# A change to a kernel

A Trainium2 kernel in Tile. Each change is traced through the code before it is run; then its result is given, and at the end why.

## The inputs

From the reference program:

~~~python
D_MODEL = 1024
BATCH = 1
SEQ = 1024
DEPTH = 1
N_MIXERS = 2
FNET_GROUPS = 8
FNET_GROUP_DIM = D_MODEL // FNET_GROUPS
DIFF_HEADS = 8
DK = D_MODEL // (2 * DIFF_HEADS)
DV = 2 * DK
QK_WIDTH = DIFF_HEADS * 2 * DK
V_WIDTH = DIFF_HEADS * DV
Q_BLOCK = 128
ALIBI_MAX_BIAS = 8.0
D_FF = 2816
CONV_WIDTH = 3
LN_EPS = 1e-5
ALPHA = (2.0 * DEPTH) ** 0.25
BETA = (8.0 * DEPTH) ** -0.25
kernel_name = "hybrid_fnet_diffattn_encoder"
_drawn_inputs = setup_inputs
def setup_inputs(seed: int = 0) -> dict:
    key = jax.random.key(seed)
    keys = iter(jax.random.split(key, 64))
    def nrm(shape, scale):
        return jax.random.normal(next(keys), shape, jnp.float32) * scale
    def gain(n):
        return 1.0 + nrm((n,), 0.02)
    d = {}
    d["x"] = nrm((BATCH, SEQ, D_MODEL), 1.0)
    d["c"] = nrm((BATCH, D_MODEL), 1.0)
    def ada(prefix):
        d[prefix + "ada_w"] = nrm((D_MODEL, 6 * D_MODEL), 0.5 * D_MODEL ** -0.5)
        d[prefix + "ada_b"] = nrm((6 * D_MODEL,), 0.01)
    def ln(name):
        d[name + "_g"] = gain(D_MODEL)
        d[name + "_b"] = nrm((D_MODEL,), 0.01)
    def ffn(prefix):
        d[prefix + "ffn_w_up"] = nrm((D_MODEL, 2 * D_FF), BETA * D_MODEL ** -0.5)
        d[prefix + "ffn_conv_w"] = nrm((CONV_WIDTH, 2 * D_FF), CONV_WIDTH ** -0.5)
        d[prefix + "ffn_conv_b"] = nrm((2 * D_FF,), 0.01)
        d[prefix + "ffn_w_down"] = nrm((D_FF, D_MODEL), BETA * D_FF ** -0.5)
    ada("l0_")
    d["l0_fnet_w_out"] = nrm((D_MODEL, D_MODEL), BETA * D_MODEL ** -0.5)
    ln("l0_ln_mix")
    ffn("l0_")
    ln("l0_ln_ffn")
    ada("l1_")
    w_qk = nrm((D_MODEL, 2 * QK_WIDTH), D_MODEL ** -0.5)
    w_v = nrm((D_MODEL, V_WIDTH), BETA * D_MODEL ** -0.5)
    d["l1_attn_w_in"] = jnp.concatenate([w_qk, w_v], axis=1)
    d["l1_attn_lambda_q1"] = nrm((DK,), 0.1)
    d["l1_attn_lambda_k1"] = nrm((DK,), 0.1)
    d["l1_attn_lambda_q2"] = nrm((DK,), 0.1)
    d["l1_attn_lambda_k2"] = nrm((DK,), 0.1)
    d["l1_attn_subln_g"] = gain(DV)
    d["l1_attn_w_out"] = nrm((V_WIDTH, D_MODEL), BETA * V_WIDTH ** -0.5)
    ln("l1_ln_mix")
    ffn("l1_")
    ln("l1_ln_ffn")
    return d
def setup_inputs(seed=0):
    import zlib
    import numpy as np
    out = dict(_drawn_inputs(seed))
    spreads = {}
    factors = {'l0_ada_b': 8.0,
     'l0_ln_mix_g': 7.338,
     'l0_ln_mix_b': 14.852,
     'l0_ffn_conv_b': 64.0,
     'l0_ln_ffn_g': 8.004,
     'l0_ln_ffn_b': 16.336,
     'l0_ffn_w_up': 3.813,
     'l0_ffn_conv_w': 3.782,
     'l0_ffn_w_down': 3.751}
    for name, (base, spread) in spreads.items():
        noise = np.random.default_rng([zlib.crc32(name.encode()), seed]).standard_normal(out[name].shape)
        drawn = base * np.exp(spread * noise) if base else spread * noise
        out[name] = __import__('jax').numpy.asarray(drawn.astype(out[name].dtype))
    for name, factor in factors.items():
        out[name] = (out[name] * factor).astype(out[name].dtype)
    return out
~~~

## The kernel

This version passes the check below. Parts that the changes do not touch are left out, as marked.

~~~python
import math
from contextlib import ExitStack, nullcontext
import concourse.bass as bass
import concourse.tile as tile
from concourse import mybir
from concourse._compat import with_exitstack
F32 = mybir.dt.float32
F32R = mybir.dt.float32r
AF = mybir.ActivationFunctionType
ALU = mybir.AluOpType
MS = bass.MemoryType
S = 1024
D = 1024
F = 2816
NB = F // 128
KT = D // 128
ALPHA = 2.0 ** 0.25
EPS = 1e-5
HALF_DC = 0.5 * S / math.sqrt(S * 128.0)
ON_POOL = frozenset((
    "ve2",
))
IN_NAMES = (
# ... lines 24 to 27 left out
def encoder_layer(ctx: ExitStack, tc: tile.TileContext, I, out: bass.AP):
    nc = tc.nc
    act, dve, pool, pe, sp = nc.scalar, nc.vector, nc.gpsimd, nc.tensor, nc.sync
    cp = ctx.enter_context(tc.tile_pool(name="cp", bufs=1))
    sm = ctx.enter_context(tc.tile_pool(name="sm", bufs=6))
    big = ctx.enter_context(tc.tile_pool(name="big", bufs=1))
    dram = ctx.enter_context(tc.tile_pool(name="dram", bufs=1, space=MS.DRAM))
    def slot(i, shape, dt, name):
        return big.tile([128] + list(shape), dt, tag=f"s{i}", name=name)
    x1d = dram.tile([S, D], F32, name="x1d")
    gd = dram.tile([NB, 128, S], F32, name="gd")
    def split(hi, lo, src, eng=None):
        act.activation(hi, src, AF.Copy)
        (eng or dve).tensor_tensor(lo, src, hi, ALU.subtract)
    def E(name):
        return pool if name in ON_POOL else dve
    mhalf = cp.tile([128, 1], F32, name="mhalf")
    pool.memset(mhalf, -0.5)
    ccol = cp.tile([128, KT], F32, name="ccol")
# ... lines 47 to 50 left out
    def c1_load(n):
        while len(stage_c1) < n:
            i = len(stage_c1)
            r = slot(36 + i, [2, 512], F32, f"c1raw{i}")
            sp.dma_start(r, I["dft_seq"][i])
            stage_c1.append(r)
    for pr in pairs:
        for t in pr[::-1]:
# ... lines 59 to 61 left out
    sel = cp.tile([128, 4, 128], F32, tag="sel", name="sel")
# ... lines 63 to 65 left out
    ca = cp.tile([128, KT], F32, name="ca")
    act.activation(ca, ccol, AF.Silu)
    cb = cp.tile([128, KT, 32], F32, name="cb")
    dve.tensor_copy(cb, ca.unsqueeze(2).broadcast_to([128, KT, 32]))
    ps = ctx.enter_context(tc.tile_pool(name="ps", bufs=1, space=MS.PSUM))
    def bank(i, name, shape=(512,)):
        return ps.tile([128] + list(shape), F32, tag=f"b{i}", name=name)
    n_x = [5]
    def xbank(name):
        n_x[0] += 1
        return bank(n_x[0] % 8, name)
    mod_r = {}
    n_aw = [0]
    AW = {1: (31, 32, 33, 34, 35, 47), 2: (31, 32, 33, 44), 0: (31, 32, 33, 44), 3: (31, 32, 33, 44),
          4: (31, 32, 33, 4, 5), 5: (31, 32, 28, 29)}
    def ada_load(sec, part=0, parts=1):
        n = 1024 // parts
        abt = cp.tile([128, 256], F32, tag="abt", bufs=2, name=f"abt{sec}_{part}")
# ... lines 84 to 86 left out
        for i in range(KT // parts):
            sl = AW[sec]
            w = slot(sl[(i if sec in (4, 5) else n_aw[0]) % len(sl)], [parts, n], F32, f"aw{sec}_{part}_{i}")
            n_aw[0] += 1
            rows = I["ada_w"][128 * parts * i : 128 * parts * (i + 1), c0 : c0 + n]
# ... lines 92 to 95 left out
    adab = cp.tile([128, 6, 8], F32, name="adab")
    sp.dma_start(adab, I["ada_bc"].rearrange("s p k -> p s k"))
    def ada_mm(sec, loaded, col=None, bk=7, plus=0.0, c0=0, kts=range(KT)):
# ... lines 99 to 101 left out
        pm = pms[sec]
        for kt in kts:
            for g in range(4):
                pe.matmul(pm[32 * g : 32 * g + 32, :], cb[:, kt, :], ws[kt][:, q * g : q * g + q],
                          start=(kt == 0), stop=(kt == KT - 1), tile_position=(0, 32 * g))
        if kts[-1] != KT - 1:
            return
# ... lines 109 to 121 left out
    def row_bcast(sec, dst, get_bank, scale=1.0):
        for h in range(2):
            pb = get_bank(f"bc{sec}_{h}")
            for q in range(2):
                pe.matmul(pb[:, 256 * q : 256 * q + 256], sel[:, 2 * h + q, :], mod_r[sec], start=True, stop=True)
            act.activation(dst[:, 512 * h : 512 * h + 512], pb, AF.Copy, scale=scale)
    SH1, SC1, G1, SH2, SC2, G2 = range(6)
    ident = cp.tile([128, 128], F32, name="ident")
    sp.dma_start(ident, I["ident"])
    sc1 = cp.tile([128, 8], F32, name="sc1")
    for part in range(2):
        ada_mm(SC1, ada_load(SC1, part, 2), sc1[:, 4 * part : 4 * part + 4], plus=1.0, c0=4 * part)
    sh1 = cp.tile([128, 8], F32, name="sh1")
    dch = slot(45, [512], F32, "dch")
    sp.dma_start(dch, I["dft_ch"])
    altc = cp.tile([128, 1], F32, name="altc")
    sp.dma_start(altc, I["alt"])
    nym = cp.tile([128, 8], F32, name="nym")
# ... lines 140 to 143 left out
    for t in range(4):
# ... lines 145 to 147 left out
        else:
            pr = [slot(8 + 2 * t + i, [D], F32R, f"b{i}{t}") for i in range(2)]
            pr = [{c: v[:, c : c + 512] for c in (0, 512)} for v in pr]
        bh.append(pr[0])
        bl.append(pr[1])
    eh = [[slot(16 + 4 * t + 2 * q, [D], F32R, f"eh{q}{t}") for t in range(2)] for q in range(2)]
    el = [[slot(17 + 4 * t + 2 * q, [D], F32R, f"el{q}{t}") for t in range(2)] for q in range(2)]
    n_f = [2]
    def fold_split(name, a, b, op, h, l, cs):
        if h is None:
            E(f"f{name}_{cs.start}").tensor_tensor(l, a[:, cs], b[:, cs], op)
            return
        v = slot(39 + n_f[0] % 5, [512], F32, f"f{name}_{cs.start}")
        n_f[0] += 1
        E(f"f{name}_{cs.start}").tensor_tensor(v, a[:, cs], b[:, cs], op)
        split(h, l, v, E(f"l{name}_{cs.start}"))
    def c1_split():
        for i in range(3):
            h = slot(25 + 2 * i, [2, 512], F32R, f"c1h{i}")
            l = slot(26 + 2 * i, [2, 512], F32R, f"c1l{i}")
            split(h, l, stage_c1[i], E(f"c1l{i}"))
            c1h.append(h)
            c1l.append(l)
    c1h, c1l = [], []
    for t, t4 in pairs:
        ve = sm.tile([128, 2], F32, tag="ve2", name=f"vea{t}")
        mu = sm.tile([128, 2], F32, tag="mu2", name=f"mua{t}")
        if t in (0, 2):
            junk = slot(46, [D], F32, f"junk{t}")
            su = sm.tile([128, 2], F32, tag="su2", name=f"sua{t}")
# ... lines 178 to 184 left out
        for i, tt in todo:
            st = sm.tile([128, 2, 6], F32, tag="st", name=f"sta{tt}")
            for q in range(2):
                dve.bn_stats(st[:, q, :], xt[tt][:, 512 * q : 512 * q + 512])
            mv = sm.tile([128, 2], F32, tag="mv", name=f"mva{tt}")
# ... lines 190 to 192 left out
        rs = sm.tile([128, 2], F32, tag="rs2", name=f"rsa{t}")
        pool.tensor_tensor(rs, ve, mhalf.broadcast_to([128, 2]), ALU.pow)
        nb = sm.tile([128, 2], F32, tag="nb2", name=f"nba{t}")
# ... lines 196 to 202 left out
    for c0 in (0, 512):
        cs = slice(c0, c0 + 512)
        for t, t4 in pairs:
            fold_split(f"b{t}", xt[t], xt[t4], ALU.subtract, bh[t].get(c0), bl[t].get(c0, bw.get(t)), cs)
        for t, t4 in pairs:
            E(f"s{t}_{c0}").tensor_tensor(xt[t][:, cs], xt[t][:, cs], xt[t4][:, cs], ALU.add)
        for p in (0, 1):
            for q, op in ((0, ALU.add), (1, ALU.subtract)):
                fold_split(f"e{q}{p}", xt[p], xt[p + 2], op, eh[q][p][:, cs], el[q][p][:, cs], cs)
    split(dch_h, dch_l, dch, E("dchl"))
    pool.memset(nyt.bitcast(F32), 0.0)
    for r in (0, 32, 64):
# ... lines 215 to 217 left out
    def w_prep(gp):
        a = slot(w_slots[gp][0], [D], F32, f"wa{gp}")
        b = slot((38, 42)[gp % 2], [D], F32, f"wb{gp}")
        e = slot(w_slots[gp][1], [D], F32, f"we{gp}")
        sp.dma_start(a, I["w_ab"][0, :, gp, :])
        sp.dma_start(b, I["w_ab"][1, :, gp, :])
        pool.tensor_tensor(e, a, b, ALU.add)
        pool.tensor_tensor(a, a, b, ALU.subtract)
        w_raw[gp] = (e, a)
    g1 = slot(7, [D], F32, "g1")
# ... lines 228 to 231 left out
    zn = cp.tile([128, 128], F32R, name="zn")
    pool.memset(zn.bitcast(F32), 0.0)
    dcs = cp.tile([128, 8, 2], F32, name="dcs")
    u5 = cp.tile([128, 2, 8, 2], F32R, name="u5")
    pN = bank(6, "pN")
    n_o = [0]
    def hl3(ps_ap, hi_l, lo_l, hi_r, lo_r, first, last):
        pe.matmul(ps_ap, hi_l, hi_r, start=first, stop=False)
        pe.matmul(ps_ap, hi_l, lo_r, start=False, stop=False)
        pe.matmul(ps_ap, lo_l, hi_r, start=False, stop=last)
    def obank(name):
        n_o[0] += 1
        return bank(n_o[0] % 4, name)
    def mm_odd(c):
        c0 = c // 4 * 512
        cs = slice(128 * c - c0, 128 * c - c0 + 128)
        po = obank(f"po{c}")
        for i, t in enumerate((0, 2, 1, 3)):
            if c0 not in bh[t]:
                pe.matmul(po, bw[t][:, cs], stage_c1[t // 2][:, t % 2, :], start=(i == 0), stop=(i == 3))
                continue
            hl3(po, bh[t][c0][:, cs], bl[t][c0][:, cs], c1h[t // 2][:, t % 2, :], c1l[t // 2][:, t % 2, :], i == 0, i == 3)
        return po
    def mm_even(c):
        cs = slice(128 * c, 128 * c + 128)
        pv = obank(f"pe{c}")
        for q in range(2):
            fs = slice(256 * q, 256 * q + 256)
            for t in range(2):
                hl3(pv[:, fs], eh[q][t][:, cs], el[q][t][:, cs], c1h[2][:, t, fs], c1l[2][:, t, fs], t == 0, t == 1)
        return pv
    def odd(u):
        return u.rearrange("p (h i r) -> p h i r", h=2, r=2)[:, :, :, 1]
    def even(u):
        return u.rearrange("p (h i r) -> p r h i", h=2, r=4)[:, 0:4:2]
    uv = {}
    LOOK = 2
    pos_ = {c: mm_odd(c) for c in range(LOOK)}
    for c in range(8):
# ... lines 271 to 277 left out
        act.activation(odd(uh), po_v, AF.Identity, scale=sc)
        dve.scalar_tensor_tensor(odd(ul), po_v, sc, odd(uh), ALU.mult, ALU.subtract)
        last_u = act.activation(even(uh), pv_v, AF.Identity, scale=sc)
        dve.scalar_tensor_tensor(even(ul), pv_v, sc, even(uh), ALU.mult, ALU.subtract)
        dve.tensor_scalar(dcs[:, c, :], pv[:, 0:256:128], sc, None, ALU.mult)
        uv[c] = (uh, ul)
# ... lines 284 to 292 left out
        for dst, base, rng in ((pp, 0, slice(0, 512)), (pq, 256, slice(512, 1024))):
            for e in range(2):
                uh, ul = uv[2 * gp + e]
                ls = slice(base + 128 * e, base + 128 * e + 128)
                hl3(dst, dch_h[:, ls], dch_l[:, ls], uh[:, rng], ul[:, rng], e == 0, e == 1)
        P_t[gp] = slot(36 + gp, [2, 512], F32R, f"P{gp}")
        Q_t[gp] = slot(40 + gp, [2, 512], F32R, f"Q{gp}")
        split(P_t[gp][:, 0, :], P_t[gp][:, 1, :], pp)
        pool.memset(Q_t[gp][:, :, 0:1].bitcast(F32), 0.0)
        split(Q_t[gp][:, 0, 1:512], Q_t[gp][:, 1, 1:512], pq[:, 1:512])
        if c == 1:
            row_bcast(G1, g1, lambda n: bank(4 + int(n[-1]), n), 1.0 / ALPHA)
            for gp in range(4):
                for w in w_raw[gp]:
                    dve.tensor_tensor(w, w, g1, ALU.mult)
        if c == 1:
            ada_mm(SH1, ada_load(SH1), sh1)
            shpm = cp.tile([128, 8, 2], F32, name="shpm")
            for k, sgn in ((0, 1.0), (1, -1.0)):
                dve.tensor_scalar(shpm[:, :, k], sh1, sgn * HALF_DC, None, ALU.mult)
        if c == 3:
            sh2 = cp.tile([128, 8], F32, name="sh2")
            ada_mm(SH2, ada_load(SH2), sh2)
        if c == 5:
            sc2 = cp.tile([128, 8], F32, name="sc2")
            ada_mm(SC2, ada_load(SC2), sc2, plus=1.0)
    alt = cp.tile([128, 128], F32R, name="alt")
    act.activation(alt, altc.broadcast_to([128, 128]), AF.Copy)
    W = {}
    for gp in range(4):
        for k, w in enumerate(w_raw[gp]):
            h = slot(8 + 4 * gp + 2 * k, [D], F32R, f"wh{gp}_{k}")
            l = slot(9 + 4 * gp + 2 * k, [D], F32R, f"wl{gp}_{k}")
            with tc.issue_after(last_u.ins) if gp >= 2 else nullcontext():
                split(h, l, w)
            W[gp, k] = (h, l)
    zt = slot(34, [2, 4, 128], F32R, "zt")
# ... lines 330 to 336 left out
    act.activation(wn, wr, AF.Copy)
    dve.tensor_tensor(wn[32:40], wr[32:40], wn[32:40], ALU.subtract)
    dve.tensor_tensor(dcs, dcs, shpm, ALU.add)
    split(u5[:, 0], u5[:, 1], dcs)
    p5 = bank(4, "p5", (4, 2))
    for e in range(2):
        ls = slice(128 * e, 128 * e + 128)
        hl3(p5, dch_h[:, ls], dch_l[:, ls], u5[:, 0, e::2, :], u5[:, 1, e::2, :], e == 0, e == 1)
    split(zt[:, 0, :, 0], zt[:, 1, :, 0], p5[:, :, 1])
    for gp in range(4):
        split(P_t[gp][:, 0, 0:1], P_t[gp][:, 1, 0:1], p5[:, gp, 0:1])
    p8 = bank(5, "p8", (8, 2))
    for k in range(2):
        pe.matmul(p8, alt, u5[:, k], start=(k == 0), stop=(k == 1))
    nyk = slot(44, [512], F32R, "nyk")
    act.activation(nyk[:, 1:512], pN[:, 1:512], AF.Copy)
    dve.tensor_tensor(nyk[64:72, 1:512], pN[64:72, 1:512], nyk[64:72, 1:512], ALU.subtract)
    for k, dst in ((0, nyk[:, 0:1]), (1, zn[:, 0:1])):
        n5 = cp.tile([128, 1], F32, name=f"n5_{k}")
        n5j = cp.tile([128, 8], F32, name=f"n5j_{k}")
        dve.scalar_tensor_tensor(n5j, p8[:, :, k], 1.0, nym, ALU.mult, ALU.mult, accum_out=n5)
        act.activation(dst, n5, AF.Copy)
        dve.tensor_tensor(dst[64:72], n5[64:72], dst[64:72], ALU.subtract)
    mixg = slot(47, [D], F32, "mixg")
    sp.dma_start(mixg, I["mix_g"])
# ... lines 362 to 364 left out
    def inv_std(ss, name, eps=EPS):
        ve = sm.tile([128, 1], F32, tag="ve", name=f"ve_{name}")
        dve.tensor_scalar(ve, ss, 1.0 / D, eps, ALU.mult, ALU.add)
        rs = sm.tile([128, 1], F32, tag="rs", name=f"rs_{name}")
        pool.tensor_tensor(rs, ve, mhalf, ALU.pow)
        return rs
    TILES = (1, 2, 0, 3)
    mix, hs_ = {}, {}
    def mix_mm(n_t, h, between=None):
        t = TILES[n_t]
        ts_ = slice(128 * t, 128 * t + 128)
        if h == 0:
            xr = []
            for m, src in ((0, I["x"]), (1, I["xm"])):
                v = slot(25 + (2 * n_t + m) % 3, [D], F32, f"xr{t}_{m}")
                sp.dma_start(v, src[ts_, :])
                xr.append(v)
            s_ = [slot((30, 33, 28, 29)[(2 * n_t + m) % 4], [D], F32, f"s{t}_{m}") for m in range(2)]
            mix[n_t] = xr, s_, [sm.tile([128, 2], F32, tag=f"sum{m}", name=f"sum{t}_{m}") for m in range(2)], {}
# ... lines 384 to 387 left out
        def a_mm(gp):
            hl3(pa, P_t[gp][:, 0, ts_], P_t[gp][:, 1, ts_], W[gp, 0][0][:, hs], W[gp, 0][1][:, hs], gp == 0, False)
        def b_mm(gp):
            hl3(pb, Q_t[gp][:, 0, ts_], Q_t[gp][:, 1, ts_], W[gp, 1][0][:, hs], W[gp, 1][1][:, hs],
                gp == 0, gp == 3 and t > 0)
        if (n_t, h) == (3, 1):
# ... lines 394 to 398 left out
        for gp in range(4):
            a_mm(gp)
        if between:
            between()
        for gp in range(4):
            b_mm(gp)
        pe.matmul(pa, nyk[:, ts_], wn[:, hs], start=False, stop=True)
        if t == 0:
            for gp in range(4):
                hl3(pb, zt[:, 0, gp, :], zt[:, 1, gp, :], W[gp, 0][0][:, hs], W[gp, 0][1][:, hs], False, False)
            pe.matmul(pb, zn, wn[:, hs], start=False, stop=True)
    def mix_ev(n_t, h):
        xr, s_, sums, banks = mix[n_t]
        pa, pb = banks[h]
        hs = slice(512 * h, 512 * h + 512)
        for m in range(2):
            dve.tensor_tensor(xr[m][:, hs], xr[m][:, hs], pa, ALU.add)
        for m in range(2):
            dve.scalar_tensor_tensor(s_[m][:, hs], pb, (-1.0, 1.0)[m], xr[m][:, hs], ALU.mult, ALU.add,
                                     accum_out=sums[m][:, h : h + 1])
    def mix_norm(n_t):
        t = TILES[n_t]
        xr, s_, sums, _ = mix[n_t]
        for m in range(2):
            nm = f"m{t}_{m}"
            x1 = s_[m]
            nmu = sm.tile([128, 1], F32, tag="nmu", name=f"nmu{nm}")
            dve.tensor_scalar(nmu, sums[m][:, 0:1], sums[m][:, 1:2], -1.0 / D, ALU.add, ALU.mult)
            ss = sm.tile([128, 1], F32, tag="ss", name=f"ss{nm}")
            act.activation(xr[m], x1, AF.Square, bias=nmu, accum_out=ss)
            rs = inv_std(ss, nm, EPS / ALPHA**2)
            sx = sm.tile([128, 1], F32, tag="sx", name=f"sx{nm}")
            dve.scalar_tensor_tensor(x1, x1, nmu, mixg, ALU.add, ALU.mult)
            dve.scalar_tensor_tensor(x1, x1, rs, mixb, ALU.mult, ALU.add, accum_out=sx)
            sp.dma_start(x1d[512 * m + 128 * t : 512 * m + 128 * t + 128, :], x1)
            nmu2 = sm.tile([128, 1], F32, tag="nmu2", name=f"nmv{nm}")
            dve.tensor_scalar(nmu2, sx, -1.0 / D, None, ALU.mult)
            hh = slot((35, (48, 48, 34, 34)[n_t])[m], [D], F32, f"h{nm}")
            ss2 = sm.tile([128, 1], F32, tag="ss2", name=f"st{nm}")
            act.activation(hh, x1, AF.Square, bias=nmu2, accum_out=ss2)
            rs2 = inv_std(ss2, "h" + nm)
            nb = sm.tile([128, 1], F32, tag="nb", name=f"nb{nm}")
            pool.tensor_tensor(nb, nmu2, rs2, ALU.mult)
            if n_t < 3 or m:
                pool.tensor_scalar(hh, x1, rs2, nb, ALU.mult, ALU.add)
            else:
                act.activation(hh, x1, AF.Identity, scale=rs2, bias=nb)
            hs_[n_t, m] = hh
    def mix_tr(n_t, m, qs=(0, 1)):
        t = TILES[n_t]
        ts_ = slice(128 * t, 128 * t + 128)
        hh, nm = hs_[n_t, m], f"m{t}_{m}"
        for q in qs:
            pt = bank(6 + q, f"tr{nm}_{q}", (4, 128))
            for b in range(4):
                k = 4 * q + b
                pe.transpose(pt[:, b, :], hh[:, 128 * k : 128 * k + 128], ident)
            for b in range(4):
                k = 4 * q + b
                if m == 0:
                    parts = [(h2t[k][:, ts_], pt[:, b, :])]
                elif t == 0:
                    parts = [(h2t[k][:, 512:513], pt[:, b, 0:1]), (h2t[k][:, 897:1024][:, ::-1], pt[:, b, 1:128])]
                else:
                    parts = [(h2t[k][:, 897 - 128 * t : 1025 - 128 * t][:, ::-1], pt[:, b, :])]
                for dst, src in parts:
                    if n_t < 2 or (n_t == 2 and m == 0) or b % 2:
                        act.activation(dst, src, AF.Identity, scale=sc2[:, k : k + 1], bias=sh2[:, k : k + 1])
                    else:
                        dve.tensor_scalar(dst, src, sc2[:, k : k + 1], sh2[:, k : k + 1], ALU.mult, ALU.add)
    raws = {}
    def up_load(j):
        sl = {0: (24, 27), 1: (40, 41)}.get(j, (27, 30) if j % 2 else (28, 29))
        raws[j] = []
        for q in range(2):
            r = slot(sl[q], [4, 256], F32, f"wu{j}_{q}")
            sp.dma_start(r, I["w_up"][j, q])
            raws[j].append(r)
    def plain_w(j, slots, vs=(0, 1)):
        res = {}
        for kh in range(2):
            for v in vs:
                o = slot(slots[2 * kh + v], [2, 4, 128], F32R, f"a{j}_{kh}{v}")
                src = raws[j][kh][:, :, 128 * v : 128 * v + 128]
                act.activation(o[:, 0], src, AF.Copy)
                E(f"a{j}").tensor_tensor(o[:, 1], src, o[:, 0], ALU.subtract)
                for q in range(4):
                    res[4 * kh + q, v] = (o[:, 0, q, :], o[:, 1, q, :])
        return res
    def ends(a):
        return a.rearrange("p (a b) -> p a b", b=128)[:, 0::7]
    GRP = (lambda a: a[:, 128:384], lambda a: a[:, 641:897], ends, lambda a: a[:, 384:642])
    front = ExitStack()
    front.enter_context(tc.manual_schedule(engines={mybir.EngineType.PE}))
    l_g2 = ada_load(G2)
    for n_t in range(4):
        if n_t < 2:
            mix_mm(n_t, 0, lambda: ada_mm(G2, l_g2, kts=range(4 * n_t, 4 * n_t + 4)))
        else:
            mix_mm(n_t, 0, lambda: mix_tr(n_t - 2, 0))
        mix_ev(n_t, 0)
        if n_t == 3:
            break
        mix_mm(n_t, 1, (lambda: mix_tr(0, 1)) if n_t == 2 else None)
        mix_ev(n_t, 1)
        mix_norm(n_t)
        if n_t == 2:
            up_load(0)
    a0 = plain_w(0, (31, 45, 32, 44), (0,))
    mix_mm(3, 1)
    T_slots = list(range(8, 24)) + list(range(36, 44)) + [35, 44, 25, 26]
    B = {(kh, ph): [h2t[4 * kh + q][:, 512 * ph : 512 * ph + 512] for q in range(4)] for kh in range(2) for ph in range(2)}
    Hh = [slot(T_slots[2 * k], [S], F32R, f"Hh{k}") for k in range(KT)]
    Hl = [slot(T_slots[2 * k + 1], [S], F32R, f"Hl{k}") for k in range(KT)]
    ops = {}
    def h_split(gi):
        parts = (slice(0, 128), slice(897, 1024)) if gi == 2 else ((128, 384), (641, 897), None, (384, 642))[gi]
        for g in parts if gi == 2 else (slice(*parts),):
            for k in range(KT):
                split(Hh[k][:, g], Hl[k][:, g], h2t[k][:, g], dve)
    mix_tr(1, 1)
    h_split(0)
    a0.update(plain_w(0, (31, 45, 32, 44), (1,)))
    mix_ev(3, 1)
    up_load(1)
    mix_norm(3)
    def quarter(kh, ph):
        r = slice(512 * ph, 512 * ph + 512)
        return [Hh[4 * kh + q][:, r] for q in range(4)], [Hl[4 * kh + q][:, r] for q in range(4)]
    for kh in range(2):
        ops[f"B{kh + 1}1"], ops[f"B{kh + 1}2"] = quarter(kh, 0), quarter(kh, 1)
    def t_op(name, n, pieces):
        hi, lo = [], []
        for i in range(2):
            h = slot(T_slots[16 + 4 * n + 2 * i], [2, 512], F32R, f"T{name}h{i}")
            l = slot(T_slots[17 + 4 * n + 2 * i], [2, 512], F32R, f"T{name}l{i}")
            for q in range(2):
                split(h[:, q, :], l[:, q, :], pieces[2 * i + q])
                hi.append(h[:, q, :])
                lo.append(l[:, q, :])
        ops[name] = (hi, lo)
    def comb(name, x, y, op, sl):
        out_ = []
        for i in range(2):
            v = slot(sl + i, [2, 512], F32, f"{name}_{i}") if sl is not None else None
            for q in range(2):
                o = x[2 * i + q] if v is None else v[:, q, :]
                E(name).tensor_tensor(o, x[2 * i + q], y[2 * i + q], op)
                out_.append(o)
        return out_
    cw = cp.tile([128, NB, 2, 4], F32, name="cw")
    sp.dma_start(cw, I["cw"])
    def plain_mm(acc, w, v, g):
        for k in range(KT):
            hl3(acc, *w[k, v], g(Hh[k]), g(Hl[k]), k == 0, k == KT - 1)
    def gated(j, u_v, u_g):
        tv = []
        for v, u in ((0, u_v), (1, u_g)):
            tt = slot(3 + (2 * j + v) % 3, [S], F32, f"t{j}_{v}")
            w = cw[:, j, v, :]
            act.activation(tt, u, AF.Identity, scale=w[:, 1:2], bias=w[:, 3:4])
            dve.scalar_tensor_tensor(tt[:, 1:S], u[:, 0 : S - 1], w[:, 0:1], tt[:, 1:S], ALU.mult, ALU.add)
            dve.scalar_tensor_tensor(tt[:, 0 : S - 1], u[:, 1:S], w[:, 2:3], tt[:, 0 : S - 1], ALU.mult, ALU.add)
            tv.append(tt)
        act.activation(tv[1], tv[1], AF.Gelu)
        gg = u_g
        dve.scalar_tensor_tensor(gg[:, 0:512], tv[0][:, 0:512], -1.0, tv[1][:, 0:512], ALU.mult, ALU.mult)
        dve.tensor_tensor(gg[:, 512:513], tv[0][:, 512:513], tv[1][:, 512:513], ALU.mult)
        dve.tensor_tensor(gg[:, 513:1024][:, ::-1], tv[0][:, 513:1024], tv[1][:, 513:1024], ALU.mult)
        pool.dma_start(gd[j], gg)
    uf = [[slot(i, [S], F32, f"u{j}_{v}") for v, i in enumerate(sl)] for j, sl in enumerate(((48, 27), (24, 33)))]
    n_f1 = [0]
    first_w = {0: a0}
    def first_mm(j, gi):
        g = GRP[gi]
        for v in range(2):
            dst = g(uf[j][v])
            acc = bank((4, 5, 0, 1, 2, 3)[n_f1[0] % 6], f"x{j}_{gi}{v}", tuple(dst.shape[1:]))
            n_f1[0] += 1
            plain_mm(acc, first_w[j], v, g)
            act.activation(dst, acc, AF.Copy)
    first_mm(0, 0)
    h_split(1)
    mix_tr(2, 0)
    first_w[1] = plain_w(1, (36, 37, 38, 39))
    first_mm(0, 1)
    first_mm(1, 0)
    mix_tr(2, 1)
    h_split(2)
    first_mm(1, 1)
    mix_tr(3, 0)
    first_mm(0, 2)
    mix_tr(3, 1)
    first_mm(1, 2)
    h_split(3)
    first_mm(0, 3)
    T1 = comb("T1", B[0, 1], B[0, 0], ALU.subtract, 25)
    T2 = comb("T2", B[1, 1], T1, ALU.subtract, 46)
    t_op("T2", 1, T2)
    T3 = comb("T3", B[1, 1], B[0, 1], ALU.subtract, 34)
    T4 = comb("T4", T2, B[1, 0], ALU.subtract, None)
    first_mm(1, 3)
    front.close()
    t_op("T1", 0, T1)
    ops["T3"] = ops["B12"]
    for q in range(4):
        split(ops["T3"][0][q], ops["T3"][1][q], T3[q])
    t_op("T4", 2, T4)
    A_slots = [33, 45, 48, 34, 24, 47, 46]
    A_first = {2: [45, 30, 45, 34, 45, 47, 46], 3: [34, 45, 48, 34, 45, 47, 46]}
    for j in range(2, NB):
        up_load(j)
        raw = raws[j]
        A11, A21 = raw[0][:, :, 0:128], raw[0][:, :, 128:256]
        A12, A22 = raw[1][:, :, 0:128], raw[1][:, :, 128:256]
        S12 = slot(31, [2, 4, 128], F32, f"S12_{j}")
        S34 = slot(32, [2, 4, 128], F32, f"S34_{j}")
        S1, S2, S3, S4 = S12[:, 0], S12[:, 1], S34[:, 0], S34[:, 1]
        pool.tensor_tensor(S1, A21, A22, ALU.add)
        pool.tensor_tensor(S2, S1, A11, ALU.subtract)
        pool.tensor_tensor(S3, A11, A21, ALU.subtract)
        pool.tensor_tensor(S4, A12, S2, ALU.subtract)
        def product(n, a, tname):
            o = slot(A_first.get(j, A_slots)[n], [2, 4, 128], F32R, f"a{j}_{n}")
            split(o[:, 0], o[:, 1], a)
            acc = xbank(f"x{j}_{n}")
            th, tl = ops[tname]
            for kt in range(4):
                hl3(acc, o[:, 0, kt, :], o[:, 1, kt, :], th[kt], tl[kt], kt == 0, kt == 3)
            return acc
        if j == NB - 1:
            g2 = slot(29, [D], F32, "g2")
            row_bcast(G2, g2, xbank)
        p12 = slot(6, [2, 512], F32, f"p12_{j}")
        u34 = slot(7, [2, 512], F32, f"u34_{j}")
        p1, u2, u3, u4 = p12[:, 0], p12[:, 1], u34[:, 0], u34[:, 1]
        uv_ = slot((2 * j) % 3, [S], F32, f"uv{j}")
        ug_ = slot((2 * j + 1) % 3, [S], F32, f"ug{j}")
        x = product(0, A11, "B11")
        act.activation(p1, x, AF.Copy)
        x = product(1, S2, "T2")
        dve.tensor_tensor(u2, x, p1, ALU.add)
        x = product(2, A12, "B21")
        dve.tensor_tensor(uv_[:, 0:512], x, p1, ALU.add)
        x5 = product(3, S1, "T1")
        dve.tensor_tensor(u4, x5, u2, ALU.add)
        if j < 4:
            gated(j - 2, *uf[j - 2])
        x = product(4, S3, "T3")
        dve.tensor_tensor(u3, x, u2, ALU.add)
        dve.tensor_tensor(ug_[:, 512:], x5, u3, ALU.add)
        x = product(5, S4, "B22")
        dve.tensor_tensor(uv_[:, 512:], x, u4, ALU.add)
        x = product(6, A22, "T4")
        dve.tensor_tensor(ug_[:, 0:512], u3, x, ALU.subtract)
        gated(j, uv_, ug_)
    NK = NB // 2
    PAIRS = [(k, min(2, NK - k)) for k in range(0, NK, 2)]
    NP = len(PAIRS)
    by_end = T_slots[20:24] + T_slots[16:20] + T_slots[:16]
    bq = {kn: by_end[6 * n : 6 * n + 6] for n, kn in enumerate(((0, 0), (1, 0), (0, 1), (1, 1)))}
    Bq = {}
    n_g = [0]
    raw_g, Sg = {}, {}
    def w_load(kh, nh, i, slots=None):
        k, n = PAIRS[i]
        w = slot((slots or bq[kh, nh])[i], [n, 512], F32, f"wd{kh}{nh}_{k}{'r' if slots else ''}")
        r0 = 128 * (NK * kh + k)
        sp.dma_start(w, I["w_down"][r0 : r0 + 128 * n, 512 * nh : 512 * nh + 512].rearrange("(k p) n -> p k n", p=128))
        Bq[kh, nh, i] = w
    def g_load(mh, kh, i, dst=None):
        k, n = PAIRS[i]
        n_g[0] += dst is None
        g = dst if dst is not None else slot((33, 34, 47, 48)[n_g[0] % 4 - 1], [n, 512], F32, f"gr{n_g[0]}")
        k0 = NK * kh + k
        sp.dma_start(g, gd[k0 : k0 + n, :, 512 * mh : 512 * mh + 512].rearrange("k p c -> p k c"))
        return g
    def sub(eng, d, x, y):
        eng.tensor_tensor(d, x, y, ALU.subtract)
        return d
    def block(i, of, name):
        return slot(bq[of][i], [PAIRS[i][1], 512], F32, f"{name}{i}")
    W_OF = {1: (0, 0), 2: (1, 0), 5: (0, 1), 6: (1, 1)}
    def load_w(p, i):
        if p in W_OF:
            w_load(*W_OF[p], i)
    def load_g(p, i):
        if p == 1:
            raw_g[p, i] = g_load(0, 0, i)
        elif p == 2:
            raw_g[p, i] = g_load(0, 1, i, block(i, (1, 1), "gA12_"))
        elif p == 5:
            Sg[i] = g_load(1, 0, i, block(i, (1, 0), "Sg"))
            raw_g[p, i] = g_load(1, 1, i)
        elif p == 7:
            raw_g[p, i] = g_load(0, 0, i)
        elif p == 4:
            raw_g[p, i] = g_load(1, 1, i, block(i, (1, 0), "gA22_"))
    ADDED = {6: (0, 0), 3: (0, 1), 7: (1, 0)}
    def add_block(p, i):
        if p not in ADDED:
            return
        mh, kh = ADDED[p]
        k, n = PAIRS[i]
        k0 = NK * kh + k
        pool.dma_start(raw_g[p, i] if p == 7 else Sg[i],
                       gd[k0 : k0 + n, :, 512 * mh : 512 * mh + 512].rearrange("k p c -> p k c"), accum_op=ALU.add)
    def comb_w(p, i):
        B = {(kh, nh): Bq.get((kh, nh, i)) for kh in range(2) for nh in range(2)}
        if p in (1, 2):
            return B[p - 1, 0]
        if p == 3:
            return B[1, 1]
        if p == 7:
            return B[0, 0]
        if p == 4:
            return B[0, 1]
        d, x, y = {5: ((0, 1), (0, 1), (0, 0)), 6: ((0, 1), (0, 1), (1, 1))}[p]
        dve.tensor_tensor(B[d], B[x], B[y], ALU.subtract)
        return B[d]
    def add_w(p, i):
        if p == 7:
            pool.dma_start(Bq[0, 0, i], Bq[0, 1, i], accum_op=ALU.add)
        elif p == 4:
            k, n = PAIRS[i]
            r0 = 128 * (NK + k)
            pool.dma_start(Bq[0, 1, i], I["w_down"][r0 : r0 + 128 * n, 0:512].rearrange("(k p) n -> p k n", p=128),
                           accum_op=ALU.add)
    def comb_g(p, i):
        r = raw_g.pop((p, i), None)
        if p == 5:
            dve.tensor_tensor(Sg[i], Sg[i], r, ALU.add)
        return Sg[i] if p in (5, 6, 3) else r
    fin = bq[0, 0] + bq[1, 1]
    n_op = [0]
    def operands(p, i, ab):
        res = []
        single = PAIRS[i][1] == 1 and p not in (7, 4)
        k = n_op[0] % 2
        n_op[0] += PAIRS[i][1] == 2 and not (p == 4 and i < 3)
        for side in range(2):
            hs, ls = (((28, 31), (32, 24)), ((45, 46), (27, 30)))[side]
            h_s, l_s = hs[k], ls[k]
            if p == 4:
                if i in (0, 1, 2, 5):
                    h_s, l_s = fin[2 * (i % 5) + side], fin[6 + 2 * (i % 5) + side]
            if single:
                hl = slot((25, 26)[side], [2, 512], F32R, f"d{p}_{side}s{i}")
                h, l = hl[:, 0:1], hl[:, 1:2]
            else:
                h = slot(h_s, [PAIRS[i][1], 512], F32R, f"d{p}_{side}h{i}")
                l = slot(l_s, [PAIRS[i][1], 512], F32R, f"d{p}_{side}l{i}")
            split(h, l, ab[side], E(f"lo{p}_{i}_{side}"))
            res += [h, l]
        return res
    L, R = slice(0, 512), slice(512, 1024)
    C = [[slot(c, [D], F32, f"C{hf}_{m}") for m, c in enumerate(sl)] for hf, sl in enumerate(((0, 1, 4, 5), (2, 6, 7, 3)))]
    xr = {}
    def xu_load(m, h):
        v = slot((35, 44)[m % 2], [512], F32, f"xu{m}_{h}")
        sp.dma_start(v, x1d[128 * m : 128 * m + 128, 512 * h : 512 * h + 512])
        xr[0, m, h] = v
    def x_load(half, m):
        xr[half, m] = slot((35, 44, 47, 48)[m], [D], F32, f"xf{half}_{m}")
        r0 = 512 * half + 128 * m
        sp.dma_start(xr[half, m], x1d[r0 : r0 + 128, :])
    def store(half, m):
        r0 = 512 * half + 128 * m
        (pool, sp)[half].dma_start(out[r0 : r0 + 128, :], C[half][m])
    def evac(p, m, x):
        c0, c1 = C[0][m], C[1][m]
        nm = f"f{p}{m}"
        if p == 1:
            act.activation(c1[:, L], x, AF.Copy, scale=-1.0)
        elif p == 2:
            dve.tensor_tensor(c0[:, L], c1[:, L], x, ALU.subtract)
        elif p == 5:
            act.activation(c1[:, R], x, AF.Copy)
        elif p == 6:
            dve.tensor_tensor(c1[:, L], c1[:, L], x, ALU.subtract)
            dve.tensor_tensor(c1[:, R], c1[:, R], c1[:, L], ALU.add)
        elif p == 3:
            dve.tensor_tensor(c0[:, R], c1[:, R], x, ALU.subtract)
        elif p == 7:
            dve.tensor_tensor(c1[:, R], c1[:, R], x, ALU.add)
            dve.tensor_tensor(c1[:, L], c1[:, L], x, ALU.add)
        else:
            st = st1[m]
            t = slot((33, 34)[m % 2], [512], F32, f"pg{m}")
            n = 512 // x_parts(m)
            rs = sm.tile([128, 1], F32, tag="rs", name=f"rs{nm}")
            if m in sq_rows:
                dve.tensor_tensor(t, x[0], g2[:, L], ALU.mult)
                dve.scalar_tensor_tensor(c1[:, L], t, 1.0, c1[:, L], ALU.mult, ALU.add, accum_out=st[:, 0:1])
                nmu = sm.tile([128, 1], F32, tag="nmu", name=f"nmu{nm}")
                dve.tensor_scalar(nmu, st[:, 0:1], st[:, 1:2], -1.0 / D, ALU.add, ALU.mult)
                ss = sm.tile([128, 1], F32, tag="ss", name=f"ss{nm}")
                junk = cp.tile([128, D], mybir.dt.bfloat16, tag="sel", name=f"junk{nm}")
                act.activation(junk, c1, AF.Square, bias=nmu, accum_out=ss)
                ve = sm.tile([128, 1], F32, tag="ve", name=f"ve{nm}")
                dve.tensor_scalar(ve, ss, 1.0 / D, EPS, ALU.mult, ALU.add)
                pool.tensor_tensor(rs, ve, mhalf, ALU.pow)
            else:
                for k in range(0, 512, n):
                    dve.tensor_tensor(t[:, k : k + n], x[k // n], g2[:, k : k + n], ALU.mult)
                    dve.tensor_tensor(c1[:, k : k + n], c1[:, k : k + n], t[:, k : k + n], ALU.add)
                    dve.bn_stats(st[:, k // n, :], c1[:, k : k + n])
                mv = sm.tile([128, 2], F32, tag="mv", name=f"mv{nm}")
                dve.bn_aggr(mv, st)
                ve = sm.tile([128, 1], F32, tag="ve", name=f"ve{nm}")
                dve.tensor_scalar(ve, mv[:, 1:2], EPS, None, ALU.add)
                pool.tensor_tensor(rs, ve, mhalf, ALU.pow)
                nmu = sm.tile([128, 1], F32, tag="nmu", name=f"nmu{nm}")
                dve.tensor_scalar(nmu, mv[:, 0:1], -1.0, None, ALU.mult)
            nd = D
            lo, hi = slice(0, nd), slice(nd, D)
            if nd < D:
                nb = sm.tile([128, 1], F32, tag="nb", name=f"nb{nm}")
                E(f"nbt{m}").tensor_tensor(nb, nmu, rs, ALU.mult)
                act.activation(c1[:, hi], c1[:, hi], AF.Identity, scale=rs, bias=nb)
                E(f"ng{m}").tensor_tensor(c1[:, hi], c1[:, hi], ffg[:, hi], ALU.mult)
                E(f"nf{m}").tensor_tensor(c1[:, hi], c1[:, hi], ffb[:, hi], ALU.add)
            if nd:
                dve.scalar_tensor_tensor(c1[:, lo], c1[:, lo], nmu, ffg[:, lo], ALU.add, ALU.mult)
                dve.scalar_tensor_tensor(c1[:, lo], c1[:, lo], rs, ffb[:, lo], ALU.mult, ALU.add)
            store(1, m)
    sq_rows = (0, 1, 2)
    def x_parts(m):
        return 2 if m in (3,) else 1
    sums = [cp.tile([128, 2], F32, name=f"sumu{m}") for m in range(4)]
    def upper_half(m, h):
        c0, hs = C[0][m][:, 512 * h : 512 * h + 512], slice(512 * h, 512 * h + 512)
        E(f"uh{h}").tensor_tensor(c0, c0, g2[:, hs], ALU.mult)
        dve.scalar_tensor_tensor(c0, xr[0, m, h], ALPHA, c0, ALU.mult, ALU.add, accum_out=sums[m][:, h : h + 1])
    def upper(m):
        nmu = sm.tile([128, 1], F32, tag="nmu", name=f"nmufu{m}")
        dve.tensor_scalar(nmu, sums[m][:, 0:1], sums[m][:, 1:2], -1.0 / D, ALU.add, ALU.mult)
        normed(0, m, nmu)
    def normed(half, m, nmu):
        c, nm = C[half][m], f"fn{half}{m}"
        ss = sm.tile([128, 1], F32, tag="ss", name=f"ss{nm}")
        junk = cp.tile([128, D], mybir.dt.bfloat16, tag="sel", name=f"junk{nm}")
        act.activation(junk, c, AF.Square, bias=nmu, accum_out=ss)
        rs = inv_std(ss, nm)
        nb = sm.tile([128, 1], F32, tag="nb", name=f"nb{nm}")
        E(f"unb{m}").tensor_tensor(nb, nmu, rs, ALU.mult)
        act.activation(c, c, AF.Identity, scale=rs, bias=nb)
        E(f"ug{m}").tensor_tensor(c, c, ffg, ALU.mult)
        E(f"ub{m}").tensor_tensor(c, c, ffb, ALU.add)
        store(half, m)
    st1 = []
    def lower(m):
# ... lines 851 to 855 left out
        if m in sq_rows:
            st = sm.tile([128, 2], F32, tag=f"stl{m}", bufs=1, name=f"stl{m}")
            dve.scalar_tensor_tensor(c1[:, R], xr[1, m][:, R], ALPHA, c1[:, R], ALU.mult, ALU.add, accum_out=st[:, 1:2])
            st1.append(st)
            return
        dve.scalar_tensor_tensor(c1[:, R], xr[1, m][:, R], ALPHA, c1[:, R], ALU.mult, ALU.add)
        st = sm.tile([128, D // n, 6], F32, tag=f"stl{m}", bufs=1, name=f"stl{m}")
        for k in range(512, D, n):
            dve.bn_stats(st[:, k // n, :], c1[:, k : k + n])
        st1.append(st)
    order = (1, 2, 5, 6, 3, 7, 4)
    steps = [(p, i) for p in order for i in range(NP)]
    ready, early, opnd, loaded, added, added_w, prepared, split_n = {}, {}, {}, 0, 0, 0, 0, 0
    TAIL = {3: 2, 7: 2, 4: 4}
    acc, late = None, []
    XL = {(7, 5): (1, 0), (4, 0): (1, 1), (4, 1): (1, 2), (4, 2): (1, 3)}
    UL = {**{(6, i): (i - 1, 0) for i in range(1, 5)}, **{((7, i) if i else (3, 5)): (i, 1) for i in range(4)}}
    U0 = {(6, i + 1): i - 1 for i in range(1, 5)}
    U1 = {(7, i + 1): i for i in range(4)}
    ctx.enter_context(tc.manual_schedule(engines={mybir.EngineType.SP, mybir.EngineType.Pool}))
    for n, (p, i) in enumerate(steps):
        while loaded < min(len(steps), n + 7):
            p_, i_ = steps[loaded]
            if p_ != 5:
# ... lines 880 to 883 left out
            loaded += 1
        while added < min(len(steps), n + 5):
            add_block(*steps[added])
            added += 1
        while added_w < min(len(steps), n + 9):
            add_w(*steps[added_w])
            added_w += 1
        if 5 <= n < 5 + NP:
            early[5, n - 5] = comb_w(5, n - 5)
        while prepared < min(len(steps), n + 3):
            st_ = steps[prepared]
            ready[st_] = comb_g(*st_), early.pop(st_) if st_ in early else comb_w(*st_)
# ... lines 896 to 902 left out
        if i == 0:
            acc = [[xbank(f"o{p}_{m}{c}")[:, : 512 // n] for c in range(n)]
                   for m, n in enumerate(x_parts(m) if p == 4 else 1 for m in range(4))]
            late = []
# ... lines 907 to 911 left out
        if p == 4 and 0 <= i - 1 < 4:
            lower(i - 1)
        while split_n < min(len(steps), n + 2):
            opnd[steps[split_n]] = operands(*steps[split_n], ready.pop(steps[split_n]))
            split_n += 1
        late.append((PAIRS[i], opnd.pop((p, i))))
        if (p, i) in U1:
            upper_half(U1[p, i], 1)
            upper(U1[p, i])
        tail = TAIL.get(p, 0)
        if i < NP - max(tail, 1):
            todo, final = [late.pop()], False
# ... lines 924 to 927 left out
        for m in range(4):
            ms = slice(128 * m, 128 * m + 128)
            w = 512 // len(acc[m])
            for c, a in enumerate(acc[m]):
                cs = slice(w * c, w * c + w)
                for (k, kn), (gh, gl, wh, wl) in todo:
                    for q in range(kn):
                        hl3(a, gh[:, q, ms], gl[:, q, ms], wh[:, q, cs], wl[:, q, cs], k + q == 0, k + q == NK - 1)
            if final:
                evac(p, m, acc[m] if p == 4 else acc[m][0])
def _constants():
    import numpy as np
    scale = 1.0 / math.sqrt(S * 128.0)
    n = np.arange(S // 2)[:, None]
    def cs(k, f):
        return f(2.0 * np.pi * ((n * k[None, :]) % S) / S) * scale
# ... lines 944 to 976 left out
def _order():
    return list(range(513)) + list(range(1023, 512, -1))
def arrange(i):
    import numpy as np
    def rows(v):
        return np.ascontiguousarray(np.broadcast_to(v, (128, v.shape[0])))
# ... lines 983 to 1010 left out
def kernel(**inputs):
# ... lines 1012 to 1017 left out
    aps = {
        k: nc.dram_tensor(f"in_{k}_dram", a.shape, mybir.dt.from_np(a.dtype), kind="ExternalInput").ap()
        for k, a in arrays.items()
    }
    out = nc.dram_tensor("out_0_dram", (S, D), F32, kind="ExternalOutput").ap()
# ... lines 1023 to 1027 left out
~~~

## The check

Each version is built for the chip and then run in the instruction-level simulator with its race detector on. The run must end, and the outputs must be finite and agree with the reference within bounds. A version can fail by a data race, a semaphore race, a deadlock, NaN or inf, wrong values, a read of memory that it has not written, or a refusal by the build. The simulator fills memory that was never written with NaN and refuses most reads of bytes that still belong to an earlier tile. Tile gives a tile its slot at its first write; tiles of one tag take their slots in the order in which the code first writes them, while other ready work may be reordered; a deadlock over slots is found when the kernel is built. The race detector takes semaphore waits and drains, with what follows from them, as order. Queue order serves between TensorE's matmuls and transposes, except in the row-tile case below; on another engine it does not order a compute instruction's write after an earlier compute instruction's read, whatever the distance. It also counts as data races, when nothing orders them, two engines on one PSUM bank and 32-partition quadrant, reads included; two matmuls from different row tiles of one tiling mode into one bank and quadrant; and two Pool instructions in which different Q7 cores both read or both write the same 16 partitions, the cores being counted from each operand's start partition. A wait on an engine's compute instruction covers its earlier compute instructions. Most reads of SBUF or PSUM bytes last written under another tensor's name are refused, padding included.

## Change 1, to the kernel above

~~~diff
--- before.py
+++ after.py
@@ -589,21 +589,24 @@
     mix_tr(3, 0)
     first_mm(0, 2)
     mix_tr(3, 1)
+    front.enter_context(tc.manual_schedule(engines={mybir.EngineType.DVE, mybir.EngineType.Activation}))
+    h_split(3)
     first_mm(1, 2)
-    h_split(3)
-    first_mm(0, 3)
     T1 = comb("T1", B[0, 1], B[0, 0], ALU.subtract, 25)
     T2 = comb("T2", B[1, 1], T1, ALU.subtract, 46)
+    first_mm(0, 3)
     t_op("T2", 1, T2)
     T3 = comb("T3", B[1, 1], B[0, 1], ALU.subtract, 34)
     T4 = comb("T4", T2, B[1, 0], ALU.subtract, None)
-    first_mm(1, 3)
-    front.close()
-    t_op("T1", 0, T1)
     ops["T3"] = ops["B12"]
-    for q in range(4):
-        split(ops["T3"][0][q], ops["T3"][1][q], T3[q])
-    t_op("T4", 2, T4)
+    def t3_split(qs):
+        for q in qs:
+            split(ops["T3"][0][q], ops["T3"][1][q], T3[q])
+    between = {
+        (2, 0): lambda: t_op("T1", 0, T1),
+        (2, 1): lambda: t3_split(range(4)),
+        (2, 2): lambda: t_op("T4", 2, T4),
+    }
     A_slots = [33, 45, 48, 34, 24, 47, 46]
     A_first = {2: [45, 30, 45, 34, 45, 47, 46], 3: [34, 45, 48, 34, 45, 47, 46]}
     for j in range(2, NB):
@@ -618,14 +621,27 @@
         pool.tensor_tensor(S2, S1, A11, ALU.subtract)
         pool.tensor_tensor(S3, A11, A21, ALU.subtract)
         pool.tensor_tensor(S4, A12, S2, ALU.subtract)
-        def product(n, a, tname):
-            o = slot(A_first.get(j, A_slots)[n], [2, 4, 128], F32R, f"a{j}_{n}")
-            split(o[:, 0], o[:, 1], a)
+        a_of = (A11, S2, A12, S1, S3, S4, A22)
+        o_of = []
+        def a_split(upto):
+            while len(o_of) < min(upto, 7):
+                n = len(o_of)
+                o = slot(A_first.get(j, A_slots)[n], [2, 4, 128], F32R, f"a{j}_{n}")
+                split(o[:, 0], o[:, 1], a_of[n])
+                o_of.append(o)
+        def product(n, tname):
+            a_split(n + 1)
             acc = xbank(f"x{j}_{n}")
+            if j == 2:
+                a_split(n + 3)
+                between.get((j, n), lambda: None)()
             th, tl = ops[tname]
             for kt in range(4):
-                hl3(acc, o[:, 0, kt, :], o[:, 1, kt, :], th[kt], tl[kt], kt == 0, kt == 3)
+                hl3(acc, o_of[n][:, 0, kt, :], o_of[n][:, 1, kt, :], th[kt], tl[kt], kt == 0, kt == 3)
             return acc
+        if j == 2:
+            a_split(2)
+            first_mm(1, 3)
         if j == NB - 1:
             g2 = slot(29, [D], F32, "g2")
             row_bcast(G2, g2, xbank)
@@ -634,23 +650,25 @@
         p1, u2, u3, u4 = p12[:, 0], p12[:, 1], u34[:, 0], u34[:, 1]
         uv_ = slot((2 * j) % 3, [S], F32, f"uv{j}")
         ug_ = slot((2 * j + 1) % 3, [S], F32, f"ug{j}")
-        x = product(0, A11, "B11")
+        x = product(0, "B11")
         act.activation(p1, x, AF.Copy)
-        x = product(1, S2, "T2")
+        x = product(1, "T2")
         dve.tensor_tensor(u2, x, p1, ALU.add)
-        x = product(2, A12, "B21")
+        x = product(2, "B21")
         dve.tensor_tensor(uv_[:, 0:512], x, p1, ALU.add)
-        x5 = product(3, S1, "T1")
+        x5 = product(3, "T1")
         dve.tensor_tensor(u4, x5, u2, ALU.add)
+        x = product(4, "T3")
+        dve.tensor_tensor(u3, x, u2, ALU.add)
+        dve.tensor_tensor(ug_[:, 512:], x5, u3, ALU.add)
+        x = product(5, "B22")
+        dve.tensor_tensor(uv_[:, 512:], x, u4, ALU.add)
+        x = product(6, "T4")
+        dve.tensor_tensor(ug_[:, 0:512], u3, x, ALU.subtract)
+        if j == 2:
+            front.close()
         if j < 4:
             gated(j - 2, *uf[j - 2])
-        x = product(4, S3, "T3")
-        dve.tensor_tensor(u3, x, u2, ALU.add)
-        dve.tensor_tensor(ug_[:, 512:], x5, u3, ALU.add)
-        x = product(5, S4, "B22")
-        dve.tensor_tensor(uv_[:, 512:], x, u4, ALU.add)
-        x = product(6, A22, "T4")
-        dve.tensor_tensor(ug_[:, 0:512], u3, x, ALU.subtract)
         gated(j, uv_, ug_)
     NK = NB // 2
     PAIRS = [(k, min(2, NK - k)) for k in range(0, NK, 2)]
~~~

### Trace

1. The diff, in order.
 - Hunk 1a: `front.enter_context(tc.manual_schedule(engines={DVE, Activation}))` after `mix_tr(3, 1)`. ACT and DVE join PE in code order. `h_split(3)` moves before `first_mm(1, 2)`, and `first_mm(0, 3)` moves after the T2 comb.
 - Hunk 1b: `first_mm(1, 3)`, `front.close()`, `t_op("T1")`, the T3 split and `t_op("T4")` leave the place before the loop. The last three become entries of `between` at (2,0), (2,1), (2,2). Tags of these three: s25, s26, s34 to s39, s44, s46, s47, and Hh/Hl 0 to 3 right half.
 - Hunk 2: `product` loses its operand and uses `a_split`. For j == 2 it runs `a_split(n + 3)` and then the `between` entry. Tags s45, s30, s34, s47, s46; banks through `xbank`.
 - End of hunk 2: `a_split(2)` and `first_mm(1, 3)` run inside j == 2. Hunk 3: `gated(j - 2, ...)` moves after product 6, and `front.close()` comes just before it.

2. Moved `h_split(3)`. It reads `h2t[k][:, 384:642]`, whose last columns come from `mix_tr(3, *)`, traced just before. It writes Hh/Hl columns 384 to 641. `first_mm(1, 2)` reads `ends(...)`, columns 0 to 127 and 896 to 1023, written by `h_split(0)` to `h_split(2)`. `first_mm(0, 3)` reads 384 to 641 after the split. These reads have their writers in front.

3. Combs. `T1` goes to s25/s26, `T2` to s46/s47, `T3` to s34/s35; T4 is in place over T2. `t_op("T2", 1, T2)` reads T2 before comb T4 overwrites it in code order, and DVE and ACT are both in code order. T2's planes use `T_slots[20..23]` = 40, 41, 42, 43. s40/s41 held `wu1_0`/`wu1_1`, read by `plain_w(1, ...)` earlier. No trouble.

4. `between[(2, 0)]`: `t_op("T1", 0, T1)` takes `T_slots[16..19]` = 36 to 39. These hold first_w[1], from `plain_w(1, (36, 37, 38, 39))`. Could T1's planes be written ahead of the last reader? `first_mm(1, 3)` is traced before `product(0, "B11")`, so its matmuls are ahead and depend on nothing later. Closed.

5. `a_of = (A11, S2, A12, S1, S3, S4, A22)` against the old calls: products 0 to 6 used A11, S2, A12, S1, S3, S4, A22. The same.

6. Running `a_split` by hand for j == 2, with `A_first[2]` = [45, 30, 45, 34, 45, 47, 46].
 - `a_split(2)`: a2_0 in s45, a2_1 in s30. s45 held part of a0, last read by `first_mm(0, 3)`, traced before. s30 is clear of `up_load(2)`, which uses (28, 29).
 - `product(0)`: `a_split(1)` nothing; `a_split(3)` makes a2_2 in s45; then t_op T1; then the matmuls reading a2_0.
 - `product(1)`: `a_split(2)` nothing; `a_split(4)` makes a2_3 in s34; then `t3_split(range(4))`; then the matmuls.
 - `product(2)`: `a_split(5)` makes a2_4 in s45; then t_op T4.
 - `product(3)`: a2_5 in s47; `product(4)`: a2_6 in s46.

7. Question: does a2_2 in s45 lock up? Its first write, on ACT, must wait until a2_0 is released by the twelve matmuls of product 0, which are traced later but sit on PE. Those need a2_0's halves, `ops["B11"]` and the accumulator bank. All ACT and DVE writers of these come before a2_2 in their orders. Ahead on PE is `first_mm(1, 3)`, whose accumulators and operands need only earlier ACT work. PE therefore advances, frees a2_0, and ACT goes on. This wait crosses engines without a cycle.

8. Question: does a2_3 in s34 behave alike? The previous owner of tag s34 is T3's first tile: `T3 = comb("T3", B[1, 1], B[0, 1], ALU.subtract, 34)` makes `slot(sl + i, ...)`, so T3_0 is in s34 and T3_1 in s35. T3_0 holds T3[0] and T3[1]. `big` has `bufs=1`, so a2_3 cannot have s34 until every access of T3_0 is done.
 The accesses are DVE's comb writes and, in `t3_split`, `split(ops["T3"][0][q], ops["T3"][1][q], T3[q])` for q = 0 and 1. `split` reads its source on ACT (`act.activation(hi, src, AF.Copy)`) and again on DVE.
 Those reads are traced after `a_split(4)`. The first write of a2_3 is `act.activation(o[:, 0], S1, Copy)`, also on ACT.

9. Could ACT do the T3 reads first? Normally other ready work may be moved ahead, but the manual schedule of Activation entered in hunk 1a still holds: `front.close()` stands after `product(6, "T4")`. So ACT's order is: write a2_3, then the T3 splits. The write waits for s34's release; the release waits for T3_0's ACT reads, which stand behind that write. DVE has the same shape: its `tensor_tensor(lo, src, hi)` for a2_3 comes before its reads of T3_0. Nothing on PE can break it, since no PE instruction reads T3_0. In the earlier version the T3 splits came before the loop and so before a2_3, and here that order is reversed.

10. The remaining places. T4's planes use `T_slots[24..27]` = 35, 44, 25, 26: s35's T3_1 would be read at (2,1), s25/s26's T1 at (2,0), and s44's a0 part by `first_mm(0, 3)`; all are in front of (2,2). a2_5 in s47 and a2_6 in s46 follow T4's reads at (2,2). T3's planes overwrite the B12 halves (columns 512 to 1023 of Hh/Hl 0 to 3), last read by `first_mm(1, 3)` before. Only s34 is taken too soon.

11. The moved `gated(0, ...)` and `gated(1, ...)` use s3 to s5 and the uf tiles, while uv_/ug_ of j = 2 are in s1 and s2. p12 and u34 are in s6 and s7. Their order adds no shared tag.

12. Weighing: the s34 cycle is fixed by code order on one engine and a single-buffer tag, so it holds on every schedule and would be found at build, before any value is computed. No printed line suggests an earlier race or refusal. The forecast is a deadlock over slot 34 between a2_3's first write and the T3 splits.

Verdict before the run: it deadlocks (chance of passing: 4 in 100).

### Result

The version deadlocked.

~~~text
DeadlockException: Deadlock detected!
Tile wu4_1_2763 (needed by I-2764, InstDMACopy from kernel.py::475) is waiting for a slot of tag 's29' of pool 'big' (bufs=1); all of that tag's slots are held by wu2_1_2357.
Tile wd00_0_5430 (needed by I-5431, InstDMACopy from kernel.py::685) is waiting for a slot of tag 's40' of pool 'big' (bufs=1); all of that tag's slots are held by TT2h0_2333.
Tile wu6_0_3055 (needed by I-3056, InstDMACopy from kernel.py::475) is waiting for a slot of tag 's28' of pool 'big' (bufs=1); all of that tag's slots are held by wu4_0_2761.
Tile a2_3_2457 (needed by I-2458, InstActivation from kernel.py::40) is waiting for a slot of tag 's34' of pool 'big' (bufs=1); all of that tag's slots are held by T3_0_2345.
Tile a4_0_2775 (needed by I-2776, InstActivation from kernel.py::40) is waiting for a slot of tag 's33' of pool 'big' (bufs=1); all of that tag's slots are held by u1_1_1798.
Tile wu5_1_2910 (needed by I-2911, InstDMACopy from kernel.py::475) is waiting for a slot of tag 's30' of pool 'big' (bufs=1); all of that tag's slots are held by wu3_1_2603.
Tile x3_2_2652 (needed by I-2653, InstMatmult from kernel.py::239) is waiting for a slot of tag 'b7' of pool 'ps' (bufs=1); all of that tag's slots are held by x2_1_2456.
Tile wu5_0_2908 (needed by I-2909, InstDMACopy from kernel.py::475) is waiting for a slot of tag 's27' of pool 'big' (bufs=1); all of that tag's slots are held by wu3_0_2601.
Tile S12_3_2605 (needed by I-2607, InstTensorTensor from kernel.py::620) is waiting for a slot of tag 's31' of pool 'big' (bufs=1); all of that tag's slots are held by S12_2_2359.
Tile S34_3_2606 (needed by I-2609, InstTensorTensor from kernel.py::622) is waiting for a slot of tag 's32' of pool 'big' (bufs=1); all of that tag's slots are held by S34_2_2360.
If the tiles on a line above must be live at the same time, raise bufs= for their tag or give some of them another tag.
[cut]
~~~

## Trying a fix

Steps 8 and 9 already found this fault. The message's fourth line matches them: `a2_3_2457` (I-2458, the ACT copy in `split`) waits for `s34`, held by `T3_0_2345`. The `s29`, `s40`, `s28` and `b7` lines show stalls behind it. The repair tried here puts T3's reads before `a_split(4)`.

~~~diff
--- before.py
+++ after.py
@@ -634,6 +634,6 @@
             acc = xbank(f"x{j}_{n}")
             if j == 2:
+                between.get((j, n), lambda: None)()
                 a_split(n + 3)
-                between.get((j, n), lambda: None)()
             th, tl = ops[tname]
             for kt in range(4):
~~~

T3_0's last reads on ACT and DVE now stand ahead of a2_3's first write, so s34 frees. T1's planes need only `first_mm(1, 3)`, and T4's need slots whose readers are earlier. The waits of a2_2 and a2_4 for s45 still rest on products 0 and 2, whose operands are written before. No tile is added. The remaining risk is a second cycle or a race behind the first, perhaps around left-out tiles or the moved `gated` calls; it looks modest. Chance of passing: 85 in 100.

The patched version passed the check.

The run confirms that the swap ends the deadlock and that no second fault stood behind it in this check; the patched version was not run on a chip. It cures the fault. It gives up some of the prefetch: `a2_2`, `a2_3` and `a2_4` now come behind the T1, T3 and T4 splits. Only n == 1 needed the swap, which could be made there alone; no run tested that.

## Why change 1 failed

The rule comes from the text of the check and the code: a tile takes its slot at its first write, and `big` has `bufs=1`, so a first write waits for the last use of the tile before it. Where the engine is held in code order, a last use on that same engine may not be traced behind the write; one on another engine may, as with `a2_2` and product 0, so long as it waits for nothing behind the write. In the original kernel the T3 splits were traced before the loop, ahead of `a2_3`.

On a chip. The build stops while the instructions are being ordered, so no program exists and nothing reaches a chip.

The trace in hindsight. The forecast was right, and steps 8 and 9 decided it. One clause in step 7 is too narrow: it says that the accumulators and operands of `first_mm(1, 3)` need only earlier ACT work, but the low halves, those in `Hl` and in `first_w[1]`, are written by DVE or, where a name is in `ON_POOL`, by Pool; `a1` is not, so here it is DVE. Those writes are traced earlier too, so the step's conclusion stands. Step 2 also names `h_split(0)` among the writers of the columns that `first_mm(1, 2)` reads, but it writes columns 128 to 383; column 896 comes from `h_split(1)` and the rest from `h_split(2)`, so the conclusion stands. Step 9 took `manual_schedule` to mean code order without a printed definition; both results agree with it. Step 7's closing about s45 is borne out by the patched version, which keeps `a2_0`, `a2_2` and `a2_4` in that tag, each written before the matmuls that free it for the next, and passes. Steps 8 and 9 rested on no left-out line.

To carry over. When an engine is held in code order, check for each first write that it makes into a `bufs=1` tag that the previous tile's uses on that same engine are traced earlier, and that its uses on other engines wait for nothing traced behind the write on that engine.
